# A change to a kernel

A Trainium2 kernel in raw Bass. Each change is traced through the code before it is run; then its result is given, and at the end why.

## The inputs

From the reference program:

~~~python
D_MODEL = 1024
BATCH = 1
SEQ = 1024
DEPTH = 2
DEC_BATCH = 8
DEC_SEQ = 4
PAST_LEN = 256
PAGE_SIZE = 128
N_A_LAYERS = DEPTH // 2
N_B_LAYERS = DEPTH - N_A_LAYERS
D_RNN = D_MODEL
N_RG_BLOCKS = 8
RG_BLOCK = D_RNN // N_RG_BLOCKS
RG_CONV_W = 4
RG_C = 8.0
HEAD_DIM = 64
N_HEADS = D_MODEL // (2 * HEAD_DIM)
D_K = N_HEADS * 2 * HEAD_DIM
D_V = N_HEADS * 2 * HEAD_DIM
ATTN_SCALE = HEAD_DIM ** -0.5
D_FF = 3 * D_MODEL
FFN_CONV_W = 3
N_BUCKETS = 32
MAX_DISTANCE = 128
Q_BLOCK = 128
EPS = 1e-6
NEG_INF = -1e30
kernel_name = 'yoco_rglru_diffattn_step'
~~~

The reference program's inputs, by name, type and shape:

~~~text
x_prompt: float32 [1, 1024, 1024]
x_sample: float32 [8, 4, 1024]
state_rglru_h: float32 [1, 8, 1024]
state_rglru_conv: float32 [1, 8, 3, 1024]
state_ffn_conv: float32 [2, 8, 2, 6144]
cache_k: float32 [20, 128, 8, 2, 64]
cache_v: float32 [20, 128, 8, 128]
page_table: int32 [8, 2]
rel_bias: float32 [32, 8]
norm_mix: float32 [2, 1024]
norm_ffn: float32 [2, 1024]
final_norm: float32 [1024]
rg_w_in: float32 [1, 1024, 2048]
rg_conv_w: float32 [1, 4, 1024]
rg_conv_b: float32 [1, 1024]
rg_w_a: float32 [1, 8, 128, 128]
rg_b_a: float32 [1, 1024]
rg_w_x: float32 [1, 8, 128, 128]
rg_b_x: float32 [1, 1024]
rg_lambda: float32 [1, 1024]
rg_w_out: float32 [1, 1024, 1024]
kv_norm: float32 [1024]
w_kv: float32 [1024, 2048]
attn_w_q: float32 [1, 1024, 1024]
lam_q1: float32 [1, 64]
lam_k1: float32 [1, 64]
lam_q2: float32 [1, 64]
lam_k2: float32 [1, 64]
attn_subln: float32 [1, 128]
attn_w_o: float32 [1, 1024, 1024]
ffn_w_up: float32 [2, 1024, 6144]
ffn_conv_w: float32 [2, 3, 6144]
ffn_conv_b: float32 [2, 6144]
ffn_w_down: float32 [2, 3072, 1024]
~~~

## The kernel

This version passes the check below. Parts that the changes do not touch are left out, as marked.

~~~python
from contextlib import ExitStack
import numpy as np
import concourse.bass as bass
from concourse import mybir
P = 128
D = 1024
KT = D // P
SEQ = 1024
NB, NS = 8, 4
TS = NB * NS
T = SEQ + TS
NCH = 3
# ... lines 13 to 18 left out
HD = 64
# ... lines 20 to 31 left out
F_UNITS = 6 * GROUPS
U_A = U_F0 + F_UNITS
U_O = U_A + 3 * NH
# ... lines 35 to 39 left out
F_ACCS = 12 * GROUPS
A_A = A_F0 + F_ACCS
A_O = A_A + 2
# ... lines 43 to 57 left out
def accs_after():
# ... lines 59 to 71 left out
    out += [A_A + 1, A_A + 2] + [None] * (3 * NH - 2)
# ... lines 73 to 84 left out
NFC = (FW + 1) * 2 * FT
NCOL = C_FW + 2 * NFC
REL0 = SEQ - 1
LINE = SEQ + P
SG = 4
SBB = NB // SG
NKEY = PAST + NS
# ... lines 92 to 98 stand in the diff
    return TILES[g % 8]
# ... lines 100 to 108 stand in the diff
        h, t = divmod(g, 8)
        if 2 <= g < STEPS + 2:
            order += [("w", g - 2, b) for b in range(halves(g - 2))]
        if g < STEPS and t == 2:
            order += [("v", h, 0), ("v", h, 1), ("v", h, 2)]
        if g < STEPS and t in (0, 2, 4):
            order.append((("scores", "weights", "output")[t // 2], h))
# ... lines 116 to 125 left out
def program(nc, I, O, S):
    F32, F32R, I32 = mybir.dt.float32, mybir.dt.float32r, mybir.dt.int32
    ALU, ACT = mybir.AluOpType, mybir.ActivationFunctionType
    X_AXIS = mybir.AxisListType.X
    with ExitStack() as ctx:
# ... lines 131 to 139 left out
        X = sb("x", [P, KT, T])
# ... lines 141 to 170 left out
        RINV = sb("inverse_rms", [P, T])
# ... lines 172 to 184 left out
        LAMV = at("lam_vectors", [P, 4, HD], F32, a0)
        LAMP = at("lam_products", [P, 2, HD], F32, a0 + 1024)
# ... lines 187 to 191 left out
        def region(lo, hi):
            o = [lo]
            def place(name, shape, dt=F32):
                t = at(name, shape, dt, o[0])
                o[0] += (4 * int(np.prod(shape[1:])) + 31) // 32 * 32
                assert o[0] <= hi, name
# ... lines 198 to 201 left out
        QHI, QLO, KHI, KLO = ([] for _ in range(4))
        for p, place in enumerate((xr, yr)):
            for name, hi, lo in (("q", QHI, QLO), ("k", KHI, KLO)):
                hi.append(place(f"{name}_high{p}", [P, SEQ], F32R))
                lo.append(place(f"{name}_low{p}", [P, SEQ], F32R))
        KC = xr("k_pages", [P, NB * NPG, PAGE])
        VC = xr("v_pages", [P, NB * NPG, P])
        RAW = [yr(f"raw{p}", [P, T]) for p in range(2)]
# ... lines 210 to 238 left out
        def sem(name):
            return ctx.enter_context(nc.semaphore(name))
        w_in = [sem("w_in0"), sem("w_in1")]
        w_hi, w_lo = sem("w_hi"), sem("w_lo")
        g_in = [sem("g_in0"), sem("g_in1")]
        g_hi, g_lo = sem("g_hi"), sem("g_lo")
        acc_done = sem("acc_done")
        acc_free = [sem("acc_free0"), sem("acc_free1")]
        sq_done, sum_done, sum_mm, root_done = (
            sem(n) for n in ("sq_done", "sum_done", "sum_mm", "root_done"))
        nhi_done, nlo_done, xn_free, yt_done = (
            sem(n) for n in ("nhi_done", "nlo_done", "xn_free", "yt_done"))
        x_in = [sem(f"x_in{k}") for k in range(KT)]
        c_in, lam_in, tab_in, rst_in, fst_in = (
            sem(n) for n in ("c_in", "lam_in", "tab_in", "rst_in", "fst_in"))
        pool_const, act_const, dve_const, scal_done = (
            sem(n) for n in ("pool_const", "act_const", "dve_const", "scal_done"))
        line_mm, line_read, row_out, line_out = (
            sem(n) for n in ("line_mm", "line_read", "row_out", "line_out"))
        rec_in = sem("rec_in")
        rec_state, rec_tap, rec_used, xc_ready, xch_ready, xcl_ready, gel_ready, s_ready, sqrt_ready, h_done, y_done = (
            sem(n) for n in ("rec_state", "rec_tap", "rec_used", "xc_ready", "xch_ready", "xcl_ready",
                             "gel_ready", "s_ready", "sqrt_ready", "h_done", "y_done"))
        FS = [{n: sem(f"{n}{i}") for n in ("u_state", "u_used", "tap_done", "vc_ready", "gc_ready", "gg_ready",
                                           "hf_ready", "hh_ready", "hl_ready", "tail_out")}
              for i in range(2)]
        x_out, x_back = sem("x_out"), sem("x_back")
# ... lines 266 to 271 stand in the diff
        bias_in = [sem("bias_in0"), sem("bias_in1")]
        s_done, ttr_done, e_done, wc_done = (
            sem(n) for n in ("s_done", "ttr_done", "e_done", "wc_done"))
        osq_done, var_done, std_done, on_done = (
            sem(n) for n in ("osq_done", "var_done", "std_done", "on_done"))
        o_out, o_back = sem("o_out"), [sem(f"o_back{h}") for h in range(NH - 1)]
        pages_in, kc_in, vc_in, sb_in = (sem(n) for n in ("pages_in", "kc_in", "vc_in", "sb_in"))
        mask_in, sb_ready, sexp_done, spn_done, sc1_done, sw_done = (
            sem(n) for n in ("mask_in", "sb_ready", "sexp_done", "spn_done", "sc1_done", "sw_done"))
        osm_done, sosq_done, sostd_done, son_done, osh_done, osl_done = (
            sem(n) for n in ("osm_done", "sosq_done", "sostd_done", "son_done", "osh_done", "osl_done"))
        rg_out = sem("rg_out")
        y_out = sem("y_out")
        dve_step, act_step = sem("dve_step"), sem("act_step")
# ... lines 286 to 291 left out
        def as_acc(line):
            return line.rearrange("p (c t) -> p c t", c=NCH)
        def acc(a):
            s = a % 2
            return PS[:, 3 * s:3 * s + 3, 0:CH]
# ... lines 297 to 303 left out
        def val(base, i=None, m=0):
            return base if i is None else i * m + base
        def wait_acc(eng, a, i=None, m=0):
            eng.wait_ge(acc_done, val(a + 1, i, m))
        def wait_read(eng, a, i=None, m=0):
            eng.wait_ge(acc_free[a % 2], val(a // 2 + 1, i, m // 2))
        def wait_room(eng, a, i=None, m=0):
            if a >= 2:
                wait_read(eng, a - 2, i, m)
        def bank(e):
            return 6 + EV[e] % 2
        def wait_event(eng, *e):
            eng.wait_ge(ev_done, EV[e] + 1)
        def wait_event_read(eng, *e):
            eng.wait_ge(ev_free[EV[e] % 2], EV[e] // 2 + 1)
        def wait_weights_read(eng, g):
# ... lines 320 to 327 stand in the diff
            return 16 * sum(1 for u in range(n % 2, n + 1, 2) if u % 3)
        class Steps:
            def __init__(self, eng, s):
                self.eng, self.s, self.n = eng, s, 0
            def __call__(self, ins):
                ins.then_inc(self.s, 1)
                self.n += 1
                self.eng.wait_ge(self.s, self.n)
        @block.sync
        def _(sp):
            def load_weights(s, u):
                sp.dma_start(WRAW[:, s], I["w"][bass.ds(u, 1)].rearrange("u p k f -> p (u k) f")
                             ).then_inc(w_in[s], 16)
            def pairs(lo, hi):
                for u in range(lo, hi):
                    sp.wait_ge(w_lo, u - 1)
                    load_weights(u % 2, u)
            def load_gates(n):
                if n >= 2:
                    sp.wait_ge(g_lo, n - 1)
                sp.dma_start(GRAW[:, n % 2], I["gates"][n]).then_inc(g_in[n % 2], 16)
            def load_x(k):
                sp.dma_start(X[:, k, :], I["x"][:, k, :]).then_inc(x_in[k], 16)
            load_x(0)
            sp.dma_start(COL[:, :], I["columns"]).then_inc(c_in, 16)
# ... lines 353 to 357 left out
            sp.dma_start(LAMV[:, :, :], I["lam"]).then_inc(lam_in, 16)
            sp.dma_start(TAB[0:BUCKETS, :], I["rel_bias"]).then_inc(tab_in, 16)
            sp.dma_start(HOT[:, :], I["one_hot"]).then_inc(tab_in, 16)
            load_gates(0)
            sp.dma_start(RST[:, :, :, :], I["rg_conv_state"]).then_inc(rst_in, 16)
            sp.dma_start(H0[:, :, :], I["rg_h_state"]).then_inc(rst_in, 16)
# ... lines 364 to 366 left out
            sp.dma_start(FST[:, :, :, :], I["ffn_state"][0]).then_inc(fst_in, 16)
# ... lines 368 to 372 left out
            pairs(U_OUT, U_A)
            def strip(h):
                line = S["line"][h:h + 1, P - 1:P - 1 + P * (LINE - 1)]
                sp.dma_start(BIAS[:, h % 2], line.rearrange("h (p m) -> p (h m)", m=LINE - 1)[:, 0:SEQ]
                             ).then_inc(bias_in[h % 2], 16)
            def sample_bias(h):
                for r in range(NS):
                    off = REL0 - PAST - r
                    sp.dma_start(SBI[r:P:NS, TS:SCOLS + NS],
                                 S["row"][h:h + 1, off:off + NKEY].to_broadcast([P // NS, NKEY])
                                 ).then_inc(sb_in, 16)
            def key_pages(h):
                for c in range(NB * NPG):
                    sp.dma_start(KC[:, c], I["cache_k"][bass.ds(page[c], 1), :, h:h + 1, :].rearrange(
                        "n d h s -> d (n h s)")).then_inc(kc_in, 16)
            def value_pages(h):
                for c in range(NB * NPG):
                    sp.dma_start(VC[:, c], I["cache_v"][bass.ds(page[c], 1), :, h:h + 1, :].rearrange(
                        "n s h e -> s (n h e)")).then_inc(vc_in, 16)
            pairs(U_A, U_A + 2)
            sp.wait_ge(line_out, 16)
            strip(0)
            strip(1)
            sample_bias(0)
            sp.dma_start(PT[:, :], I["page_table"]).then_inc(pages_in, 16)
            sp.dma_start(SMK[:, :], I["sample_rows"]).then_inc(mask_in, 16)
            pairs(U_A + 2, U_A + 4)
            sp.wait_ge(pages_in, 16)
            page = [sp.value_load(PT[0:1, c:c + 1], min_val=0, max_val=NPOOL - 1)
                    for c in range(NB * NPG)]
            sp.wait_ge(x_out, 16)
            key_pages(0)
            value_pages(0)
            pairs(U_A + 4, U_A + 5)
            for h in range(NH):
                for n in (3 * h + 5, 3 * h + 6):
                    if n < 3 * NH:
                        pairs(U_A + n, U_A + n + 1)
                if h + 1 < NH:
                    wait_event(sp, "scores", h)
                    key_pages(h + 1)
                    wait_event_read(sp, "scores", h)
                    sample_bias(h + 1)
                if 3 * h + 7 < 3 * NH:
                    pairs(U_A + 3 * h + 7, U_A + 3 * h + 8)
                if h + 1 < NH:
                    wait_event(sp, "output", h)
                    value_pages(h + 1)
                if 0 < h < NH - 1:
                    sp.wait_ge(ttr_done, 16 * h)
                    strip(h + 1)
            pairs(U_O, U_O + 2)
            sp.wait_ge(chunk_done, PRODUCTS // KT)
            for h in range(NH - 1):
                sp.wait_ge(o_out, 16 * (h + 1))
                sp.dma_start(XNL[:, h, 0:SEQ].bitcast(F32), S["o"][:, h, :]).then_inc(o_back[h], 16)
                if h == NH - 3:
                    wait_event(sp, "output", NH - 1)
                    sp.wait_ge(s_done, 16 * (NH - 1))
                    sp.wait_ge(x_out, 16)
                    sp.dma_start(X[:, :, :], S["x"]).then_inc(x_back, 16)
            pairs(U_O + 2, NU)
            for k in range(KT):
                sp.wait_ge(yt_done, k + 1)
                sp.dma_start(O["y"][:, k, :], Y[:, k, :]).then_inc(y_out, 16)
            sp.wait_ge(y_out, 16 * KT)
            sp.wait_ge(rg_out, 32)
            for s in range(2):
                sp.wait_ge(kv_out[s], outs_by(3 * NH - 2 + s))
                sp.wait_ge(FS[s]["tail_out"], 16)
        @block.gpsimd
        def _(pool):
# ... lines 445 to 448 left out
            pool.affine_select(out=IDENT[:, :], in_=IDENT[:, :], compare_op=ALU.not_equal, fill=1.0,
                               base=0, pattern=[[-1, P]], channel_multiplier=1).then_inc(pool_const, 1)
            def split(u, used, i=None, m=0, stride=0):
                s = u % 2
                if used:
                    pool.wait_ge(acc_done, val(used, i, stride))
                pool.wait_ge(w_in[s], val(16 * (u // 2 + 1), i, 8 * m))
                pool.tensor_scalar(WHI[:, s], WRAW[:, s], 1.0, 0.0, ALU.mult, ALU.add
                                   ).then_inc(w_hi, 1)
                pool.wait_ge(w_hi, val(u + 1, i, m))
                pool.tensor_tensor(WLO[:, s], WRAW[:, s], WHI[:, s].bitcast(F32), ALU.subtract
                                   ).then_inc(w_lo, 1)
            def straight(lo, hi):
                for u in range(lo, hi):
# ... lines 463 to 498 left out
            def split_scaled(n):
                u = U_A + n
                s = u % 2
                if n < 4:
                    pool.wait_ge(acc_done, AFTER[u - 2])
                else:
                    pool.wait_ge(chunk_done, 3 * (n - 3))
                pool.wait_ge(w_in[s], 16 * (u // 2 + 1))
                gain = C_GKV if n % 3 else C_GMIX1
                pool.tensor_tensor(WRAW[:, s], WRAW[:, s],
                                   COL[:, gain:gain + KT].unsqueeze(2).to_broadcast([P, KT, P]),
                                   ALU.mult).then_inc(w_gain, 1)
                pool.wait_ge(w_gain, n + 1)
                pool.tensor_scalar(WHI[:, s], WRAW[:, s], 1.0, 0.0, ALU.mult, ALU.add
                                   ).then_inc(w_hi, 1)
                pool.wait_ge(w_hi, u + 1)
                pool.tensor_tensor(WLO[:, s], WRAW[:, s], WHI[:, s].bitcast(F32), ALU.subtract
                                   ).then_inc(w_lo, 1)
            def low_qk(n):
                h, k = divmod(n, 3)
                hi, lo = ((QHI, QLO), (KHI, KLO))[k]
# ... lines 520 to 530 stand in the diff
                    low_qk(n)
            for n in (3 * NH - 2,):
                if n % 3 < 2:
                    low_qk(n)
            for j in range(2):
                pool.wait_ge(chunk_done, 3 * (3 * NH + j - 3))
                split(U_O + j, 0)
# ... lines 538 to 540 left out
        def _(pe):
            def product(s, k, a, hi, lo, start, stop, whi=WHI, wlo=WLO):
                for w, r, first, final in ((whi, hi, True, False), (wlo, hi, False, False),
                                           (whi, lo, False, True)):
# ... lines 545 to 549 left out
            def unit(u, a, i=None, m=0, stride=0, lows=None, release=False):
                pe.wait_ge(w_lo, val(u + 1, i, m))
                wait_room(pe, a, i, stride)
                for k in range(KT):
                    if lows is not None:
                        pe.wait_ge(nlo_done, lows + k + 1)
                    last = product(u % 2, k, a, XNH[:, k, :], XNL[:, k, :], k == 0, k == KT - 1)
                    if release and k < KT - 1:
                        last.then_inc(xn_free, 1)
                last.then_inc(acc_done, 1)
# ... lines 560 to 586 left out
            def first(j, ks):
                for k in ks:
                    pe.wait_ge(nlo_done, k + 1)
# ... lines 590 to 603 left out
            unit(unit_gate(0), acc_gate(0))
            diag(0)
            unit(unit_rec(2), acc_rec(2))
            diag(1)
            for n in range(3, KT):
                unit(unit_rec(n), acc_rec(n))
                unit(unit_gate(n - 2), acc_gate(n - 2))
                diag(n - 1)
            unit(unit_gate(KT - 2), acc_gate(KT - 2))
            diag(KT - 1)
            unit(unit_gate(KT - 1), acc_gate(KT - 1), release=True)
            for k in range(KT):
                pe.wait_ge(nlo_done, KT + k + 1)
# ... lines 617 to 623 left out
            for i in range(0, KT // 2 - 2):
                for s in range(2):
                    unit(U_OUT + 2 + s, A_OUT + 2 + s, i, 2, 2)
            unit(U_OUT + KT - 2, A_OUT + KT - 2)
            unit(U_OUT + KT - 1, A_OUT + KT - 1, release=True)
            def ffn(l, u0, a0, lows, norm):
                def up(u, a, i=None, lows=None):
                    for j in range(4):
                        unit(u + j, a + j, i, 12, 24, lows if j == 0 else None)
                        if lows is not None and j == 0:
                            norm_sum(norm)
                def down(u, a, g, i=None):
                    pe.wait_ge(FS[l]["hl_ready"], val(2 * g + 2, i, 4))
                    for o in range(KT):
                        s = (u + o // 4) % 2
                        if o % 4 == 0:
                            pe.wait_ge(w_lo, val(u + o // 4 + 1, i, 12))
# ... lines 641 to 648 left out
                    for g in range(2):
                        up(u0 + 4 + 6 * g, up_acc(a0, g + 1, 0), i)
                        down(u0 + 8 + 6 * g, down_acc(a0, g, 0), g, i)
                g = GROUPS - 1
                u = u0 + 4 + 6 * (g - 1)
                up(u, up_acc(a0, g, 0))
                down(u + 4, down_acc(a0, g - 1, 0), g - 1)
# ... lines 656 to 663 stand in the diff
                    q, k = divmod(j, KT)
                    m, c = divmod(q, NCH)
                    if j == 0:
                        wait_read(pe, A_A)
                    if q >= 2 and k == 0:
                        pe.wait_ge(raw_done, q - 1)
                    if c == 0 and k == 0:
                        pe.wait_ge(w_lo, U_A + 2 + m + 1)
                    s, cols = (U_A + m) % 2, slice(c * CH, (c + 1) * CH)
                    pe.matmul(PS[:, q % 2, 0:CH], WHI[:, s, k, :], XNH[:, k, cols],
                              start=(k == 0), stop=False)
                    pe.matmul(PS[:, q % 2, 0:CH], WLO[:, s, k, :], XNH[:, k, cols],
                              start=False, stop=False)
                    last = pe.matmul(PS[:, q % 2, 0:CH], WHI[:, s, k, :], XNL[:, k, cols],
                                     start=False, stop=(k == KT - 1))
                    if k == KT - 1:
                        last.then_inc(chunk_done, 1)
                pos[0] = min(pos[0] + n, PRODUCTS)
# ... lines 682 to 685 left out
            def scores(g):
# ... lines 687 to 689 left out
                if t == 0:
                    pe.wait_ge(qkl_done, 2 * h + 2)
                if g:
                    pe.wait_ge(ttr_done, 2 * g)
                for b in range(0, n, 512):
                    w = min(512, n - b)
                    for j, (q, k) in enumerate(((QHI, KHI), (QLO, KHI), (QHI, KLO))):
                        for c in range(2):
                            rows = slice(c * HD, (c + 1) * HD)
# ... lines 699 to 721 left out
            def turn_values(h):
                n = 3 * h + 2
                wait_raw(pe, n)
                for half in range(2):
                    z = open_event("v", h, half)
                    for b in range(4):
                        j = 4 * half + b
                        last = pe.transpose(PS[:, z, b * P:(b + 1) * P],
                                            RAW[n % 2][:, j * P:(j + 1) * P], IDENT[:, :])
                    last.then_inc(ev_done, 1)
                z = open_event("v", h, 2)
                pe.transpose(PS[0:TS, z, 0:P], RAW[n % 2][:, SEQ:T], IDENT[:, :]).then_inc(ev_done, 1)
# ... lines 734 to 785 left out
            def project(ks):
                for k in ks:
                    pe.wait_ge(nlo_done, 4 * KT + k + 1)
                    for j in range(2):
                        if k == 0:
                            pe.wait_ge(w_lo, U_O + j + 1)
                        last = product(j, k, A_O + j, XNH[:, k, :], XNL[:, k, :], k == 0, k == KT - 1)
                        if k == KT - 1:
                            last.then_inc(acc_done, 1)
            fill(LEAD)
# ... lines 796 to 807 stand in the diff
                    sample_weights(h)
                if t == 4:
                    sample_output(h)
                if t == 5:
# ... lines 812 to 818 stand in the diff
            values(STEPS - 3)
            pe.wait_ge(sosq_done, 1)
            z = open_event("squares")
            pe.matmul(PS[:, z, 0:NH * TS], ONES[:, :], OSQ[:, :, :].rearrange("p h t -> p (h t)"),
                      start=True, stop=True).then_inc(ev_done, 1)
            turn_weights(STEPS - 1)
            pe.wait_ge(raw_done, PRODUCTS // KT)
# ... lines 826 to 835 left out
            for s in range(2, KT):
                unit(U_O + s, A_O + s, release=(s == KT - 1))
# ... lines 838 to 843 left out
        def _(act):
            step = Steps(act, act_step)
            def square(r, k):
                if k >= 2:
                    act.wait_ge(sum_done, KT * r + k - 1)
                act.activation(Z[k % 2][:, 0:T], X[:, k, :], ACT.Square).then_inc(sq_done, 1)
            def high(gain, k):
                act.activation(XNH[:, k, :], X[:, k, :], ACT.Copy, scale=col(gain + k)
                               ).then_inc(nhi_done, 1)
            def root(r):
                act.wait_ge(sum_mm, r + 1)
                act.activation(RINV[:, 0:SEQ].rearrange("p (b t) -> p b t", b=2), PS[:, 6:8, :],
                               ACT.Sqrt, bias=EPSC[:, :], scale=1.0 / D).then_inc(root_done, 1)
                act.activation(RINV[:, SEQ:T], PS[:, 2, CH:CH + TS], ACT.Sqrt, bias=EPSC[:, :],
# ... lines 858 to 870 left out
            act.activation(CARRY[:, 10:11], EPSC[:, :], ACT.Copy)
            def raw(n):
                act.wait_ge(sum_done, KT)
                wait_acc(act, acc_rec(n))
                act.activation(as_acc((Z[1], Z[3])[n][:, 0:T]), acc(acc_rec(n)), ACT.Copy
                               ).then_inc(acc_free[acc_rec(n) % 2], 1)
            def bias_line():
                act.wait_ge(line_mm, 1)
                act.activation(BLN[:, 0:SEQ].rearrange("h (c n) -> h c n", c=2), PS[0:NH, 6:8, :],
                               ACT.Copy, scale=-1.0).then_inc(line_read, 1)
                act.wait_ge(line_read, 1)
                act.wait_ge(dve_const, 3)
                act.dma_start(S["row"], BLN[:, :]).then_inc(row_out, 16)
# ... lines 884 to 899 left out
            def tap(n):
                act.wait_ge(rec_used, n + 1)
                act.activation(samples(Z[4], RW - 1)[:, :, 0:RW - 1], RST[:, n], ACT.Copy
# ... lines 903 to 911 left out
            def xc_high(n):
# ... lines 913 to 915 left out
                act.activation(XCH[:, :], XCS[n % 2][:, 0:T], ACT.Copy).then_inc(xch_ready, 1)
# ... lines 917 to 920 left out
            def recurrence(n):
# ... lines 922 to 924 left out
                act.activation(as_acc(Z[6][:, 0:T]), acc(acc_diag(n)), ACT.Tanh, scale=0.5,
                               bias=HBA[:, n:n + 1]).then_inc(acc_free[acc_diag(n) % 2], 1)
                wait_acc(act, acc_diag(n) + 1)
                act.wait_ge(h_done, n + 1)
                act.activation(as_acc(Z[1][:, 0:T]), acc(acc_diag(n) + 1), ACT.Tanh, scale=0.5,
                               bias=HBX[:, n:n + 1]).then_inc(acc_free[(acc_diag(n) + 1) % 2], 1)
# ... lines 931 to 939 left out
            def y_high(k):
                act.wait_ge(y_done, k + 1)
                act.wait_ge(xn_free, k + 1) if k < KT - 1 else wait_acc(act, acc_gate(KT - 1))
                act.activation(XNH[:, k, :], Y[:, k, :], ACT.Copy).then_inc(nhi_done, 1)
# ... lines 944 to 962 left out
            act.dma_start(S["line"].rearrange("h (p i) -> p h i", p=P),
                          S["row"].unsqueeze(0).to_broadcast([P, NH, LINE])).then_inc(line_out, 16)
            act.dma_start(O["rg_conv"], RTAIL[:, :, :, :]).then_inc(rg_out, 16)
            act.dma_start(O["rg_h"], HTAIL[:, :, :]).then_inc(rg_out, 16)
            def ffn(l, a0):
                q = FS[l]
                TMP = (Z[6], Z[3])
                def up(g, i=None):
                    for t in range(2):
                        f = 2 * g + t
                        for v in range(2):
                            n = 2 * f + v
                            if n >= 2:
                                act.wait_ge(q["u_used"], val(n - 1, i, 8))
# ... lines 977 to 979 left out
                            act.activation(samples(Z[4 + v], FW - 1)[:, :, 0:FW - 1], src, ACT.Copy
# ... lines 981 to 983 left out
                            act.wait_ge(q["u_state"], val(n + 1, i, 8))
                            if f:
                                act.wait_ge(q["gc_ready" if v else "vc_ready"], val(f, i, 4))
# ... lines 987 to 990 left out
                            act.activation(TMP[v][:, 0:m], Z[4 + v][:, 0:m], ACT.Identity,
                                           scale=w0, bias=wb).then_inc(q["tap_done"], 1)
                        act.wait_ge(q["gc_ready"], val(f + 1, i, 4))
                        act.activation(Z[1][:, 0:T], Z[1][:, 0:T], ACT.Gelu_apprx_tanh
                                       ).then_inc(q["gg_ready"], 1)
                        act.wait_ge(q["hf_ready"], val(f + 1, i, 4))
                        if g >= 2:
                            wait_acc(act, down_acc(a0, g - 2, KT - 1), i, 24)
                        act.activation(HHI[:, f % 4, :], Z[2][:, 0:T], ACT.Copy
# ... lines 1000 to 1005 left out
                up(GROUPS - 1)
                act.wait_ge(q["u_used"], 4 * GROUPS)
                act.dma_start(O["ffn_conv"][l], FTAIL[:, :, :, :]).then_inc(q["tail_out"], 16)
            norm_after_units(1, A_OUT, C_GFFN0, 0)
            act.wait_ge(fst_in, 16)
            ffn(0, A_F0)
# ... lines 1012 to 1021 stand in the diff
                if h >= 2:
                    act.wait_ge(s_done, 16 * (h - 1))
                elif h == 0:
                    act.wait_ge(x_out, 16)
                act.activation((QHI, KHI)[k][h % 2][:, :], RAW[n % 2][:, 0:SEQ], ACT.Copy
                               ).then_inc(qkh_done, 1)
            def sample_queries(h):
# ... lines 1029 to 1032 left out
                for c in range(2):
                    q = slice(c * HD, (c + 1) * HD)
                    for bb in range(SBB):
                        o = bb * (P + NS) + 8 * c
                        new = RAW[3 * h % 2][q, SEQ + bb * SG * NS:SEQ + (bb + 1) * SG * NS]
                        last = act.activation(
                            QP[q, o:o + P].rearrange("p (j y) -> p j y", j=SG)[:, :, 0:NS],
                            new.rearrange("p (j s) -> p j s", j=SG), ACT.Copy)
                last.then_inc(qs_done, 1)
            def keys_out(h):
                n = 3 * h + 1
                act.dma_start(O["k"][:, h, :], RAW[n % 2][:, :]).then_inc(kv_out[n % 2], 16)
                if h:
                    wait_event(act, "scores", h - 1)
                act.activation(KS[:, :], RAW[n % 2][:, SEQ:T], ACT.Copy).then_inc(ks_done, 1)
            def values_out(h):
                n = 3 * h + 2
                wait_raw(act, n)
                act.dma_start(O["v"][:, h, :], RAW[n % 2][:, :]).then_inc(kv_out[n % 2], 16)
                for half in range(2):
                    wait_event(act, "v", h, half)
                    act.activation(V[h % 2][:, 4 * half:4 * half + 4, :].rearrange("p t e -> p (t e)"),
                                   PS[:, bank(("v", h, half)), :], ACT.Copy
# ... lines 1056 to 1059 left out
                act.activation(VS[0:TS, :], PS[0:TS, bank(("v", h, 2)), 0:P], ACT.Copy
                               ).then_inc(ev_free[EV["v", h, 2] % 2], 1)
            def weights_back(g):
# ... lines 1063 to 1065 left out
                for half in range(halves(g)):
                    e = ("w", g, half)
                    wait_event(act, *e)
                    lo, hi = 512 * half, min(n, 512 * half + 512)
                    act.activation(WTS[g % 2][:, lo:hi], PS[:, bank(e), 0:hi - lo], ACT.Copy
# ... lines 1071 to 1088 left out
            def output_back(h, half):
# ... lines 1090 to 1093 left out
                act.activation(OTB[:, 512 * half:512 * (half + 1)], PS[:, bank(e), :], ACT.Copy,
                               scale=SUBG[:, :]).then_inc(ev_free[EV[e] % 2], 1)
                if half == 1:
                    wait_event_read(act, "ot", h, 0)
                    wait_event_read(act, "ot", h, 1)
                    act.dma_start(S["o"][:, h, :], OTB[:, :]).then_inc(o_out, 16)
# ... lines 1100 to 1103 left out
            def sample_second(h):
# ... lines 1105 to 1108 left out
                for g in range(NPG + 1):
                    rows = TS if g == 0 else P
                    out = SCN[:, :] if g == 0 else SC1[:, g - 1, :]
                    act.activation(out.rearrange("p (j r) -> p j r", j=SG),
                                   PS[0:rows, bank(e), g * P:(g + 1) * P].rearrange(
                                       "p (j r) -> p j r", j=SG)[:, :, 8:16], ACT.Copy
                                   ).then_inc(sc1_done, 1)
            def sample_back(h):
# ... lines 1117 to 1120 left out
                act.activation(SOUT[:, :, :].rearrange("p b e -> p (b e)"), PS[:, bank(e), 0:SBB * P],
                               ACT.Copy).then_inc(ev_free[EV[e] % 2], 1)
            def high_o(h):
                act.wait_ge(o_back[h], 16)
                act.activation(XNH[:, h, 0:SEQ], XNL[:, h, 0:SEQ].bitcast(F32), ACT.Copy
# ... lines 1126 to 1171 left out
            act.activation(XNH[:, :, SEQ:T], OSM[:, :, :], ACT.Copy, scale=SUBG[:, :]
# ... lines 1173 to 1177 left out
            for half in range(2):
                e = ("ot", NH - 1, half)
                wait_event(act, *e)
                act.activation(XNH[:, NH - 1, 512 * half:512 * (half + 1)], PS[:, bank(e), :], ACT.Copy,
# ... lines 1182 to 1191 left out
        def _(dve):
            step = Steps(dve, dve_step)
            MUL, ADD, SUB = ALU.mult, ALU.add, ALU.subtract
# ... lines 1195 to 1208 left out
            def evac_line(a, line, hist, i=None, m=0):
# ... lines 1210 to 1212 left out
                dve.tensor_tensor(line[:, hist:hist + c2].rearrange("p (c t) -> p c t", c=2),
                                  PS[:, b:b + 2, 0:CH],
                                  RINV[:, 0:c2].rearrange("p (c t) -> p c t", c=2), MUL)
                dve.tensor_tensor(line[:, hist + c2:hist + SEQ], PS[:, b + 2, 0:left],
                                  RINV[:, c2:SEQ], MUL)
                dve.tensor_tensor(samples(line, hist)[:, :, hist:hist + NS],
                                  PS[:, b + 2, left:CH].rearrange("p (b s) -> p b s", b=NB),
                                  RINV[:, SEQ:T].rearrange("p (b s) -> p b s", b=NB), MUL
                                  ).then_inc(acc_free[a % 2], 1)
            def evac(a, line, i=None, m=0):
                wait_acc(dve, a, i, m)
                dve.tensor_tensor(as_acc(line), acc(a), as_acc(RINV[:, :]), MUL
                                  ).then_inc(acc_free[a % 2], 1)
            def add_square(r, k):
                dve.wait_ge(sq_done, KT * r + k + 1)
# ... lines 1228 to 1233 left out
            def low(m, gain, k):
                dve.wait_ge(nhi_done, KT * m + k + 1)
                dve.scalar_tensor_tensor(XNL[:, k, :], X[:, k, :], col(gain + k),
                                         XNH[:, k, :].bitcast(F32), MUL, SUB).then_inc(nlo_done, 1)
            def inverse(r):
                dve.wait_ge(root_done, 2 * r + 2)
                step(dve.reciprocal(RINV[:, :], RINV[:, :]))
            def low_plain(done, k):
                dve.wait_ge(nhi_done, done + k + 1)
                dve.tensor_tensor(XNL[:, k, :], X[:, k, :], XNH[:, k, :].bitcast(F32), SUB
                                  ).then_inc(nlo_done, 1)
            def add_to_x(a, k, i=None, m=0, tm=0):
                wait_acc(dve, a, i, m)
                x = X[:, k, :] if not tm else tile(X, k, i, tm)
                dve.tensor_tensor(as_acc(x), acc(a), as_acc(x), ADD).then_inc(acc_free[a % 2], 1)
# ... lines 1249 to 1278 left out
            step(dve.tensor_tensor(NLAM[:, 2:3], NLAM[:, 1:2], NLAM[:, 0:1], SUB))
            step(dve.tensor_scalar(NLAM[:, 3:4], NLAM[:, 2:3], LAM_INIT, None, SUB))
            inverse(0)
            dve.wait_ge(rst_in, 32)
            REC, TI, SQ, A_, S_, G_ = Z[4], Z[1], Z[2], Z[3], Z[6], Z[5]
            def scaled_line(n):
                src = (TI, A_)[n]
                wait_read(dve, acc_rec(n))
                dve.tensor_tensor(REC[:, RW - 1:RW - 1 + SEQ], src[:, 0:SEQ], RINV[:, 0:SEQ], MUL)
                dve.tensor_tensor(samples(REC, RW - 1)[:, :, RW - 1:RW - 1 + NS],
                                  src[:, SEQ:T].rearrange("p (b s) -> p b s", b=NB),
                                  RINV[:, SEQ:T].rearrange("p (b s) -> p b s", b=NB), MUL
# ... lines 1291 to 1305 left out
            def xc_low(n):
                dve.wait_ge(xch_ready, n + 1)
                dve.tensor_tensor(XCL[:, :], XCS[n % 2][:, 0:T], XCH[:, :].bitcast(F32), SUB
                                  ).then_inc(xcl_ready, 1)
            def gate(n):
                if n:
                    dve.wait_ge(y_done, n)
                evac(acc_gate(n), G_[:, 0:T])
# ... lines 1314 to 1338 left out
            def y_low(k):
                dve.wait_ge(nhi_done, KT + k + 1)
                dve.tensor_tensor(XNL[:, k, :], Y[:, k, :], XNH[:, k, :].bitcast(F32), SUB
                                  ).then_inc(nlo_done, 1)
# ... lines 1343 to 1371 left out
            def norm_after_units(r, a0, m, gain):
# ... lines 1373 to 1380 left out
                inverse(r)
            norm_after_units(1, A_OUT, 2, C_GFFN0)
            def ffn(l, a0):
                q = FS[l]
                TMP = (Z[6], Z[3])
                def taps(g, t, v, i):
                    c = C_FW + l * NFC + v * FT + 2 * g + t
                    return [col(c + j * 2 * FT, None if i is None else i * 4) for j in range(FW + 1)]
                def arrived(g, t, v, i):
                    n = 2 * (2 * g + t) + v
                    if n >= 2:
# ... lines 1392 to 1398 stand in the diff
                    elif f:
                        dve.wait_ge(q["hf_ready"], val(f, i, 4))
                def tails(g, t, v, i):
                    c = v * FT + 2 * g + t
                    at_ = slice(c, c + 1) if i is None else bass.ds(i * 4 + c, 1)
                    src = Z[4 + v]
                    dve.tensor_copy(FTAIL[:, at_, 0, :].rearrange("p a s -> p (a s)"),
                                    src[:, SEQ:SEQ + FW - 1])
                    dve.tensor_copy(FTAIL[:, at_, 1:NB + 1, :].rearrange("p a b s -> p (a b) s"),
                                    samples(src, FW - 1)[:, :, NS:NS + FW - 1]
# ... lines 1409 to 1414 stand in the diff
                    tails(g, t, v, i)
                def gated(f, i):
                    dve.wait_ge(q["vc_ready"], val(f + 1, i, 4))
                    if f:
                        dve.wait_ge(q["hl_ready"], val(f, i, 4))
                    dve.wait_ge(q["gg_ready"], val(f + 1, i, 4))
                    dve.tensor_tensor(Z[2][:, 0:T], Z[0][:, 0:T], Z[1][:, 0:T], MUL
                                      ).then_inc(q["hf_ready"], 1)
                def low_h(f, i):
                    dve.wait_ge(q["hh_ready"], val(f + 1, i, 4))
                    dve.wait_ge(q["hf_ready"], val(f + 1, i, 4))
                    dve.tensor_tensor(HLO[:, f % 4, :], Z[2][:, 0:T], HHI[:, f % 4, :].bitcast(F32),
                                      SUB).then_inc(q["hl_ready"], 1)
                def group(g, i=None):
                    f = 2 * g
                    def outs(lo, hi):
                        if g:
                            for o in range(lo, hi):
                                add_to_x(down_acc(a0, g - 1, o), o, i, 24)
                    convolved(g, 0, 0, i)
                    convolved(g, 0, 1, i)
                    gated(f, i)
# ... lines 1437 to 1445 stand in the diff
                    gated(f + 1, i)
                    outs(3, 4)
                    low_h(f + 1, i)
                    outs(4, KT)
                step(dve.memset(Z[4][:, 0:FW - 1], 0.0))
                step(dve.memset(Z[5][:, 0:FW - 1], 0.0))
# ... lines 1452 to 1455 left out
                group(GROUPS - 1)
            ffn(0, A_F0)
            for k in range(KT):
                add_to_x(down_acc(A_F0, GROUPS - 1, k), k)
                if k:
                    low_plain(3 * KT, k - 1)
# ... lines 1462 to 1479 stand in the diff
                    dve.wait_ge(qkl_done, 2 * h + 1)
                    dve.wait_ge(qs_done, h + 1)
                elif k == 1:
                    dve.wait_ge(qkl_done, 2 * h + 2)
                    dve.wait_ge(ks_done, h + 1)
                    dve.wait_ge(kv_out[n % 2], outs_by(n - 2))
# ... lines 1486 to 1489 left out
            def evac_chunks(upto):
                for q in range(taken[0], upto):
                    m, c = divmod(q, NCH)
                    n = m + 2
                    cols = slice(c * CH, (c + 1) * CH)
                    if c == 0:
                        line_free(n)
                    dve.wait_ge(chunk_done, q + 1)
                    if n % 3 == 0:
                        dve.scalar_tensor_tensor(RAW[n % 2][:, cols], PS[:, q % 2, 0:CH], -HD ** -0.5,
                                                 RINV[:, cols], MUL, MUL).then_inc(raw_done, 1)
                    else:
# ... lines 1502 to 1507 stand in the diff
                if g >= 16 and g % 8 == 0:
                    wait_event(dve, "ot", h - 2, 1)
                e = EV["o", g]
                dve.tensor_copy(OQ[:, h % 2, i, :], PS[:, 6 + e % 2, 0:P]).then_inc(ev_free[e % 2], 1)
            def biased(g):
                h, t = divmod(g, 8)
# ... lines 1514 to 1602 left out
            def low_o(h):
                dve.wait_ge(nhi_done, 4 * KT + h + 1)
                dve.tensor_tensor(XNL[:, h, 0:SEQ], XNL[:, h, 0:SEQ].bitcast(F32),
                                  XNH[:, h, 0:SEQ].bitcast(F32), SUB).then_inc(nlo_done, 1)
            for g in range(STEPS):
                h, t = divmod(g, 8)
                if g >= 4:
                    output_rows(g - 4)
                if t == 1:
                    sample_biased(h)
                if t == 3:
                    sample_combined(h)
# ... lines 1615 to 1621 stand in the diff
                    sample_biases(h)
                if t == 2:
                    sample_normalized(h)
                if h and t == 4:
                    variance(h - 1)
                if h and t == 5:
                    scaled(h - 1)
# ... lines 1629 to 1635 stand in the diff
            combine(STEPS - 1)
            output_rows(STEPS - 3)
            wait_event_read(dve, "squares")
            step(dve.reciprocal(OSQ[:, :, :], OSQ[:, :, :]))
            dve.tensor_tensor(OSM[:, :, :], OSM[:, :, :], OSQ[:, :, :], MUL).then_inc(son_done, 1)
            dve.wait_ge(osh_done, 1)
            dve.scalar_tensor_tensor(XNL[:, :, SEQ:T], OSM[:, :, :], SUBG[:, :],
                                     XNH[:, :, SEQ:T].bitcast(F32), MUL, SUB).then_inc(osl_done, 1)
# ... lines 1644 to 1648 left out
            for half in range(2):
# ... lines 1650 to 1652 left out
                dve.scalar_tensor_tensor(XNL[:, NH - 1, cols], PS[:, 6 + e % 2, :], SUBG[:, :],
                                         XNH[:, NH - 1, cols].bitcast(F32), MUL, SUB
# ... lines 1655 to 1657 left out
            dve.memset(CARRY[:, 6:7], 0.0).then_inc(nlo_done, 1)
# ... lines 1659 to 1664 left out
            inverse(4)
            for k in range(KT):
                dve.scalar_tensor_tensor(Y[:, k, :], X[:, k, :], col(C_GOUT + k), RINV[:, :],
# ... lines 1668 to 1705 left out
def kernel(x_prompt, x_sample, state_rglru_h, state_rglru_conv, state_ffn_conv, cache_k, cache_v,
# ... lines 1707 to 1732 left out
    inputs = {
# ... lines 1734 to 1737 left out
        "lam": np.broadcast_to(lam, (P, 4, HD)),
# ... lines 1739 to 1751 left out
    I = {k: nc.dram_tensor(f"in_{k}", v.shape, dt.from_np(v.dtype), kind="ExternalInput").ap()
         for k, v in inputs.items()}
    O = {k: nc.dram_tensor(f"out_{k}", s, dt.float32, kind="ExternalOutput").ap()
         for k, s in _OUTPUTS.items()}
    S = {k: nc.dram_tensor(f"scratch_{k}", s, dt.float32, kind="Internal").ap()
         for k, s in {"x": (P, KT, T), "row": (NH, LINE), "line": (NH, P * LINE),
                       "o": (P, NH, SEQ)}.items()}
    program(nc, I, O, S)
# ... lines 1760 to 1768 left out
    return (c(y[:SEQ].reshape(1, SEQ, D)), c(y[SEQ:].reshape(NB, NS, D)),
            c(h[None, :1]), c(rc[None, :1]), c(fc[:, :1]),
            c(k[:SEQ].reshape(1, SEQ, NH, 2, HD)), c(v[:SEQ].reshape(1, SEQ, NH, 2 * HD)),
            c(h[None, 1:]), c(rc[None, 1:]), c(fc[:, 1:]),
            c(k[SEQ:].reshape(NB, NS, NH, 2, HD)), c(v[SEQ:].reshape(NB, NS, NH, 2 * HD)))
~~~

## The check

Each version is built for the chip and then run in the instruction-level simulator with its race detector on. The run must end, and the outputs must be finite and agree with the reference within bounds. A version can fail by a data race, a semaphore race, a deadlock, NaN or inf, wrong values, a read of memory that it has not written, or a refusal by the build. The simulator fills memory that was never written with NaN and refuses most reads of bytes that still belong to an earlier tile.

## Change 1, to the kernel above

~~~diff
--- before.py
+++ after.py
@@ -92,7 +92,8 @@
 SCOLS = TS + PAST
 TILES = (0, 7, 1, 6, 2, 5, 3, 4)
 STEPS = NH * 8
-LEAD = 16
+LEAD = 24
+FIRST = 28
 RATE = 9
 PRODUCTS = (3 * NH - 2) * NCH * KT
 def tile_of(g):
@@ -100,9 +101,11 @@
 def halves(g):
     return tile_of(g) // 4 + 1
 def filled(g):
-    return min(LEAD + RATE * (g + 1), PRODUCTS)
+    return LEAD if g < 0 else FIRST if g == 0 else min(16 + RATE * (g + 1), PRODUCTS)
+def portion(g):
+    return (filled(g) - filled(g - 1)) // 3
 def chunks_by(g, more):
-    return min(LEAD + RATE * g + more, PRODUCTS) // KT
+    return (filled(g - 1) + more) // KT
 def ring_order():
     order = []
     for g in range(STEPS + 3):
@@ -266,6 +269,7 @@
         w_gain = sem("w_gain")
         chunk_done, raw_done = sem("chunk_done"), sem("raw_done")
         qkh_done, qkl_done = sem("qkh_done"), sem("qkl_done")
+        q0_ready = sem("q0_ready")
         q_zero, qs_done, ks_done = sem("q_zero"), sem("qs_done"), sem("ks_done")
         kv_out = [sem("kv_out0"), sem("kv_out1")]
         ev_done, ev_free = sem("ev_done"), [sem("ev_free0"), sem("ev_free1")]
@@ -320,8 +324,10 @@
             for b in range(halves(g)):
                 wait_event_read(eng, "w", g, b)
         def wait_raw(eng, n):
-            if n < 2:
-                wait_read(eng, A_A + n)
+            if n == 0:
+                eng.wait_ge(q0_ready, 1)
+            elif n == 1:
+                wait_read(eng, A_A + 1)
             else:
                 eng.wait_ge(raw_done, 3 * (n - 1))
         def outs_by(n):
@@ -520,11 +526,8 @@
                 pool.wait_ge(qkh_done, 2 * h + k + 1)
                 pool.tensor_tensor(lo[h % 2][:, :], RAW[n % 2][:, 0:SEQ], hi[h % 2][:, :].bitcast(F32),
                                    ALU.subtract).then_inc(qkl_done, 1)
-            for n in range(3):
+            for n in range(4):
                 split_scaled(n)
-            low_qk(0)
-            low_qk(1)
-            split_scaled(3)
             for n in range(2, 3 * NH - 2):
                 split_scaled(n + 2)
                 if n % 3 < 2:
@@ -656,8 +659,8 @@
                 down(u + 6, down_acc(a0, g, 0), g)
             ffn(0, U_F0, A_F0, 2 * KT, 1)
             unit(U_A, A_A, lows=3 * KT)
+            unit(U_A + 1, A_A + 1)
             norm_sum(2)
-            unit(U_A + 1, A_A + 1)
             pos = [0]
             def fill(n):
                 for j in range(pos[0], min(pos[0] + n, PRODUCTS)):
@@ -796,12 +799,12 @@
             for g in range(STEPS):
                 h, t = divmod(g, 8)
                 scores(g)
-                fill(RATE // 3)
+                fill(portion(g))
                 if g >= 2:
                     turn_weights(g - 2)
                 if t == 2:
                     turn_values(h)
-                fill(RATE // 3)
+                fill(portion(g))
                 if t == 0:
                     sample_scores(h)
                 if t == 2:
@@ -812,7 +815,7 @@
                     sample_turn(h)
                 if g >= 3:
                     values(g - 3)
-                fill(RATE - 2 * (RATE // 3))
+                fill(filled(g) - filled(g - 1) - 2 * portion(g))
                 if h and t >= 6:
                     turn_output(h - 1, t - 6)
             turn_weights(STEPS - 2)
@@ -1012,10 +1015,12 @@
             for k in range(KT):
                 wait_read(act, down_acc(A_F0, GROUPS - 1, k))
                 act.activation(XNH[:, k, :], X[:, k, :], ACT.Copy).then_inc(nhi_done, 1)
+            act.dma_start(S["x"], X[:, :, :]).then_inc(x_out, 16)
             for k in range(KT):
                 square(2, k)
+            wait_acc(act, A_A)
+            act.activation(as_acc(RAW[0][:, :]), acc(A_A), ACT.Copy).then_inc(acc_free[A_A % 2], 1)
             root(2)
-            act.dma_start(S["x"], X[:, :, :]).then_inc(x_out, 16)
             def high_qk(n):
                 h, k = divmod(n, 3)
                 wait_raw(act, n)
@@ -1392,7 +1397,8 @@
                         dve.wait_ge(q["u_used"], val(n - 1, i, 8))
                     a = up_acc(a0, g, 2 * t + v)
                     evac_line(a, Z[4 + v], FW - 1, i, 24)
-                    dve.wait_ge(q["tap_done"], val(n + 1, i, 8))
+                def tapped(g, t, v, i):
+                    dve.wait_ge(q["tap_done"], val(2 * (2 * g + t) + v + 1, i, 8))
                     f = 2 * g + t
                     if v:
                         dve.wait_ge(q["vc_ready"], val(f + 1, i, 4))
@@ -1409,6 +1415,7 @@
                                     ).then_inc(q["u_used"], 1)
                 def convolved(g, t, v, i):
                     arrived(g, t, v, i)
+                    tapped(g, t, v, i)
                     w = taps(g, t, v, i)
                     conv_first(Z[4 + v], TMP[v], w, None, FW - 1)
                     conv_last(Z[4 + v], TMP[v], Z[v], w, FW - 1, q["gc_ready" if v else "vc_ready"])
@@ -1437,9 +1444,10 @@
                     low_h(f, i)
                     convolved(g, 1, 0, i)
                     arrived(g, 1, 1, i)
+                    outs(0, 1)
+                    tapped(g, 1, 1, i)
                     w = taps(g, 1, 1, i)
                     conv_first(Z[5], TMP[1], w, None, FW - 1)
-                    outs(0, 1)
                     conv_last(Z[5], TMP[1], Z[1], w, FW - 1, q["gc_ready"])
                     tails(g, 1, 1, i)
                     outs(1, 3)
@@ -1462,18 +1470,23 @@
             low_plain(3 * KT, KT - 1)
             for k in range(KT):
                 add_square(2, k)
-            inverse(2)
             dve.wait_ge(FS[0]["tail_out"], 16)
-            wait_acc(dve, A_A)
-            dve.scalar_tensor_tensor(as_acc(RAW[0][:, :]), acc(A_A), -HD ** -0.5, as_acc(RINV[:, :]),
-                                     MUL, MUL).then_inc(acc_free[A_A % 2], 1)
-            evac(A_A + 1, RAW[1][:, :])
             dve.memset(QP[:, :], 0.0).then_inc(q_zero, 1)
             dve.memset(VS[:, :], 0.0).then_inc(q_zero, 1)
             dve.memset(SWN[:, :], 0.0).then_inc(q_zero, 1)
             dve.wait_ge(mask_in, 16)
             step(dve.scalar_tensor_tensor(CROW[:, :], SMK[:, TS + 1:TS + 2], NLAM[:, 3:4],
                                           SMK[:, TS:TS + 1], MUL, ADD))
+            inverse(2)
+            wait_read(dve, A_A)
+            dve.scalar_tensor_tensor(RAW[0][:, :], RAW[0][:, :], -HD ** -0.5, RINV[:, :], MUL, MUL
+                                     ).then_inc(q0_ready, 1)
+            evac(A_A + 1, RAW[1][:, :])
+            def low_first(n):
+                hi, lo = ((QHI, QLO), (KHI, KLO))[n]
+                dve.wait_ge(qkh_done, n + 1)
+                dve.tensor_tensor(lo[0][:, :], RAW[n][:, 0:SEQ], hi[0][:, :].bitcast(F32), SUB
+                                  ).then_inc(qkl_done, 1)
             def line_free(n):
                 h, k = divmod(n - 2, 3)
                 if k == 0:
@@ -1502,6 +1515,9 @@
                         dve.tensor_tensor(RAW[n % 2][:, cols], PS[:, q % 2, 0:CH], RINV[:, cols], MUL
                                           ).then_inc(raw_done, 1)
                 taken[0] = max(taken[0], upto)
+            for n in range(2):
+                low_first(n)
+                evac_chunks(n + 1)
             def output_rows(g):
                 h, i = g // 8, tile_of(g)
                 wait_event(dve, "o", g)
@@ -1615,7 +1631,7 @@
                 if t == 6:
                     sample_rows(h)
                 biased(g)
-                evac_chunks(chunks_by(g, RATE // 3))
+                evac_chunks(chunks_by(g, portion(g)))
                 if g:
                     combine(g - 1)
                 if t == 0:
@@ -1629,7 +1645,7 @@
                 if g == STEPS - 2:
                     wait_event_read(dve, "turned", NH - 1)
                     dve.memset(CARRY[:, 5:6], 0.0).then_inc(osm_done, 1)
-                evac_chunks(chunks_by(g, 2 * (RATE // 3)))
+                evac_chunks(chunks_by(g, 2 * portion(g)))
                 if g >= STEPS - 6:
                     low_o(g - (STEPS - 6))
             output_rows(STEPS - 4)
~~~

### Trace

1. Hunks, in order.
 - `LEAD` becomes 24 and `FIRST = 28` is new. `filled`, `portion` and `chunks_by` set the product schedule for PSUM banks 0 and 1.
 - New semaphore `q0_ready`; `wait_raw(eng, 0)` waits on it.
 - Pool: `low_qk(0)` and `low_qk(1)` go; `split_scaled(0..3)` run together.
 - PE: `unit(U_A + 1, A_A + 1)` moves ahead of `norm_sum(2)`.
 - PE loop: fills use `portion(g)`.
 - ACT: `act.dma_start(S["x"], X...)` moves from after `root(2)` to before the squares; ACT copies accumulator `A_A` raw into `RAW[0]`.
 - DVE FFN: `tapped` is split from `arrived`; `outs(0, 1)` moves between them.
 - DVE: `inverse(2)` moves later, `RAW[0]` is scaled in place, `low_first` is new and two chunks are evacuated early.
 - DVE loop: the `chunks_by` arguments change.

2. Product counts. `filled(-1)=24`, `filled(0)=28`, `filled(1)=16+18=34`, `filled(2)=43`. Portions: (28-24)//3=1, 6//3=2, 9//3=3. The PE fills 1+1+2=4 at g=0, 2+2+2=6 at g=1 and 9 at g=2, and `min(..., PRODUCTS)` with the cap in `fill` bounds the tail. DVE at g=0 takes (24+1)//8=3 chunks, then 26//8=3; 24 products have already given 3 chunks, so no chunk is awaited before its issue. Closed.

3. Does the lead deadlock? `fill(24)` makes chunks 0, 1 and 2. Chunk 2 needs `raw_done >= 1`, which the early `evac_chunks(1)` supplies. That call follows `low_first(0)`, which needs `qkh_done >= 1`, so ACT `high_qk(0)`, so `q0_ready`; DVE sets that before. `line_free(2)` waits for `qkl_done >= 1`, now DVE's own increment, and `qs_done >= 1` from ACT, whose zeroed `QP` was set earlier on DVE. Pool's `split_scaled(4)` waits for `chunk_done >= 3`, and chunk 2's weights come from `split_scaled(2)`, earlier on Pool. No cycle in the printed lines. `scores(0)` waits `qkl_done >= 2`, which the two `low_first` calls give.

4. FFN split. `tapped(g, 1, 1, i)` waits for `2*(2g+1)+1+1 = 4g+4`, the old `n+1` with n=4g+3. `conv_first` and `conv_last` stay after it. `outs(0, 1)` needs only the earlier `down` accumulator and room; its release order on the `acc_free` parity changes relative only to work that touches no accumulator. Closed by `evac_line` remaining before it.

5. Who orders the new ACT write of `RAW[0]`? `wait_acc(act, A_A)` covers PSUM. DVE's old write came after `dve.wait_ge(FS[0]["tail_out"], 16)`; the ACT write has no such wait. Whether `FTAIL` shares those bytes is in a left-out line, so this stays open. DVE's in-place scaling waits with `wait_read(dve, A_A)`, so the two writes themselves are ordered, and readers use `q0_ready`.

6. The PSUM side of that copy. ACT reads three banks of slot `A_A % 2`, while `root(2)` reads sums from `PS[:, 2, CH:CH + TS]`, so `norm_sum(2)` writes bank 2. If `A_A` is even, ACT may read bank 2 while the PE writes it. The wait inside `norm_sum` and the parity of `A_F0` are left out, so this is possible only. The Trainium skill's PSUM page says that two engines on one bank and quadrant collide even at disjoint columns.

7. Now the moved DMA. New ACT order: the `high` copies `XNH[:, k] <- X[:, k]`, then `act.dma_start(S["x"], X[:, :, :]).then_inc(x_out, 16)`, then `square(2, k)`, which reads `X[:, k, :]` for k=0..7, and then `root(2)`. The DMA's own source is complete: `wait_read(act, down_acc(..., k))` covered every `add_to_x`. What did `x_out` guard besides the reload?

8. SP: `sp.wait_ge(x_out, 16)`, `key_pages(0)`, `value_pages(0)`. These write `KC` and `VC`, placed with `xr`. The body that binds `xr` is left out, but the pair `xr, yr`, the `x_out` wait before ACT writes `QHI` for h=0, and the reload `sp.dma_start(X[:, :, :], S["x"])` after the last use all show that `xr` lies over `X`. Offsets: four lines of 1024*4 = 4096 bytes take 0 to 16384. `KC` is 8*2*128*4 = 8192 bytes, 16384 to 24576; `VC` is 24576 to 32768. One `X` line is 1056*4 = 4224 bytes, so `KC` covers parts of `X[:, 3]` to `X[:, 5]` and `VC` parts of `X[:, 5]` to `X[:, 7]`.

9. Before the change, `x_out` followed `root(2)`, which does `act.wait_ge(sum_mm, 3)`. That came after all ACT squares and after DVE's `add_square(2, k)`, which follow `low_plain` in DVE's queue. So every read of `X` preceded the store, and `x_out` proved the region free. Now it proves that the DMA has read `X`, but not that the squares have.

10. Does another SP wait replace it? `pairs(U_A + 2, U_A + 4)` waits up to `w_lo >= U_A + 2`, the low part of `split_scaled(1)`. That Pool step waits for `acc_done >= AFTER[U_A - 1]`, a count for the last FFN weights, which precedes the final additions to `X`. `pages_in` and `line_out` come from DMAs that do not depend on the squares. `pairs(U_A + 4, U_A + 5)` comes after the key and value pages. Nothing on SP depends on `sq_done`, `sum_done`, `sum_mm` or the final `nlo_done`.

11. So `square(2, 3)` to `square(2, 7)` on ACT and the last `low_plain` on DVE (`XNL = X - XNH`) read bytes that the page DMAs may write. ACT's issue order does not help: the store is asynchronous, and SP wakes on its completion. The store moves 128*33792 bytes, about 4.3 MB, roughly 10 us at the 436 GB/s of the Trainium skill's DMA page, so squares paced by `sum_done` may sometimes finish first. That is chance, not order. If a square reads page data, the norm is also wrong.

12. ACT's write of `QHI[0]`, also over `X`, is covered: it follows `root(2)` on ACT, so the DVE readers are done by `sum_mm`. Only the SP path lost its order.

13. Weighing: steps 7 to 11 give unordered reads of `X` against DMA writes of `KC` and `VC`, on every schedule without a happens-before edge. The bank-2 overlap and the `tail_out` wait are further possible races of the same kind. No deadlock appears. The forecast is a data race on the `X` region, reported before wrong values matter.

Verdict before the run: it fails with a data race (chance of passing: 9 in 100).

### Result

The version failed with a data race.

~~~text
RaceCondition: Single-core race (core 0)
WRITE(k_pages_105) without proper synchronization with prior op READ(x_49) which is Activation instruction #285, but this WRITE is only synchronized with Activation instructions through #278. The current op is SDMA packets on HWDGE queue of SP (qSPDynamicHW) engines 0,1,2,3,4,5,6,7,8,9,10,11,12,13,14,15 (#131 on engine 0).
Prior Instruction I-20920 : ACT Activation wait:S[sum_done]>=18 out=[dt.float32@line1_76_set:[[1088, 128], [1, 1056]]] in=[dt.float32@x_49_set+3168:[[8448, 128], [1, 1056]], 0, 1, 0] func=ActivationFunctionType.Square  update:S[sq_done]++1
Current Instruction I-531 :  SP DMACopy out=[dt.float32@k_pages_105_set:[[2048, 128], [1, 128]], R64[SP_bcreg0_lo:SP_bcreg0_hi]] in=[dt.float32@in_cache_k_set:R[SP_tmp_529][[1024, 128], [1, 128]], R64[SP_bcreg0_lo:SP_bcreg0_hi]] queue=qSPDynamicHW mode=Copy oob_is_err=True cce_op=AluOpType.bypass single_packet=False ant_dge_precooked=True  update:S[kc_in]+=16
~~~

## Trying a fix

Step 11 found it: Activation #285 is square(2, 3), offset 3168 = 3*1056, wait 2*8+2 = 18; I-531 is a page copy of key_pages(0). SP needs root_done >= 6. Steps 5 and 6 left two lost guards, likely needed, restored too.

~~~diff
--- before.py
+++ after.py
@@ -408,4 +408,5 @@
                     for c in range(NB * NPG)]
             sp.wait_ge(x_out, 16)
+            sp.wait_ge(root_done, 6)
             key_pages(0)
             value_pages(0)
@@ -661,4 +662,5 @@
             unit(U_A, A_A, lows=3 * KT)
             unit(U_A + 1, A_A + 1)
+            wait_read(pe, A_A)
             norm_sum(2)
             pos = [0]
@@ -1019,4 +1021,5 @@
             for k in range(KT):
                 square(2, k)
+            act.wait_ge(FS[0]["tail_out"], 16)
             wait_acc(act, A_A)
             act.activation(as_acc(RAW[0][:, :]), acc(A_A), ACT.Copy).then_inc(acc_free[A_A % 2], 1)
~~~

root(2) follows every square on ACT and, through sum_mm, every low_plain on DVE, so root_done >= 6 orders all reads of X before the pages. Weights for both first units are loaded before that wait, and the copy of A_A needs no norm sum, so no cycle appears. The risk is a hidden overlap of QP, VS or SWN, whose memsets now precede inverse(2). Chance of passing: 76 in 100.

The patched version passed the check.

The run confirms that the three hunks together pass; the patched version was not run on a chip. It cures the fault with more order than needed: the page loads now wait for the sums and roots as well, while the early store can still overlap the squares. Waits on the last counts of `sq_done` and `nlo_done` before `key_pages(0)` would be closer. The PE and `tail_out` waits rest on left-out lines.

## Why change 1 failed

The rule comes from the Trainium skill's overview page: engines are independent, and unsynchronised access to the same memory is a real hazard. Before the change the store stood behind `root(2)`, whose `sum_mm` wait followed all readers of `X`, so `x_out` also ordered the page loads after them. A chip could square page data and spoil the norm; not run.

The trace in hindsight. The forecast was right; steps 7 to 11 decided it and hold. Step 8 rested on left-out placement lines, and the message settles that `KC` overlaps `X`.

Step 6 left the parity of `A_A` open. The printed `wait_read(pe, A_A)` guarding writes to `PS[:, q % 2, 0:CH]` points to the slot of banks 0 to 2, so a bank-2 collision was likely in the failing version, though its run did not report one. The patched version does not have it: `wait_read(pe, A_A)` now also precedes `norm_sum(2)`. On step 5's doubt over `tail_out`, the patched version restores that wait ahead of the ACT write of `RAW[0]`, so its pass does not show whether it was needed.

To carry over. When a store whose semaphore also frees an overlaid buffer is issued earlier, list every other access to the buffer's old contents and check that the waiter still follows each of them, not only the store.
